# A change to a kernel

A Trainium2 kernel in Tile for eight cores. Each change is traced through the code before it is run; then its result is given, and at the end why.

## The inputs

From the reference program:

~~~python
D_MODEL = 1024
BATCH = 1
SEQ = 1024
DEPTH = 1
GRID_W = 64
CTX_LEN = 256
A_HEAD_DIM = 64
A_HEADS = D_MODEL // A_HEAD_DIM
A_WIDTH = A_HEADS * A_HEAD_DIM
A_DECAY_LORA = 64
A_ICLR_LORA = 64
A_CONV = 3
R_QK_DIM = 256
R_HEADS = D_MODEL // R_QK_DIM
R_V_DIM = 2 * R_QK_DIM
R_QK_WIDTH = R_HEADS * R_QK_DIM
R_V_WIDTH = R_HEADS * R_V_DIM
R_CHUNK = 128
ROPE_BASE = 10000.0
NORM_EPS = 1e-6
A_GN_EPS = 64e-5
R_GN_EPS = 1e-5
L2_EPS = 1e-12
IN_SIZES = (3 * A_WIDTH, A_WIDTH, 2 * A_DECAY_LORA, 2 * A_ICLR_LORA,
            R_QK_WIDTH, R_QK_WIDTH, R_V_WIDTH, R_V_WIDTH, D_MODEL, D_MODEL)
N_IN = sum(IN_SIZES)
kernel_name = 'hybrid_rwkv7_retention_prefix_block'
_first_inputs = setup_float32
_narrow_inputs = setup_float32
~~~

The reference program's inputs, by name, type and shape, before any split over the cores:

~~~text
x: bfloat16 [1, 1024, 1024]
c: bfloat16 [1, 1024]
ctx: bfloat16 [1, 256, 1024]
c_ctx: bfloat16 [1024]
norm_w: bfloat16 [1, 1024]
ada_w: bfloat16 [1, 1024, 3072]
ada_b: bfloat16 [1, 3072]
w_in: bfloat16 [1, 1024, 12544]
a_conv: bfloat16 [1, 3, 3072]
a_w_up: bfloat16 [1, 2, 64, 1024]
a_w0: bfloat16 [1, 2, 1024]
a_a_up: bfloat16 [1, 2, 64, 1024]
a_a0: bfloat16 [1, 2, 1024]
a_k_k: bfloat16 [1, 1024]
a_k_a: bfloat16 [1, 1024]
a_r_k: bfloat16 [1, 16, 64]
a_ln_w: bfloat16 [1, 1024]
a_ln_b: bfloat16 [1, 1024]
a_w_out: bfloat16 [1, 1024, 1024]
r_decay: bfloat16 [1, 2, 4]
r_ln_w: bfloat16 [1, 2048]
r_ln_b: bfloat16 [1, 2048]
r_w_out: bfloat16 [1, 2048, 1024]
w_out: bfloat16 [1, 1024, 1024]
final_norm_w: bfloat16 [1024]
~~~

## The kernel

This version passes the check below. Parts that the changes do not touch are left out, as marked.

~~~python
import numpy as np
import ml_dtypes
import concourse.bass as bass
import concourse.tile as tile
from concourse import mybir
F32 = mybir.dt.float32
BF = mybir.dt.bfloat16
I32 = mybir.dt.int32
A = mybir.ActivationFunctionType
O = mybir.AluOpType
GROUPS = [list(range(8))]
E05 = float(np.exp(-0.5))
NK = 8
FILL = {'pm': 3.5, 'prep': 6.5, 'gram': 3.0, 'bkt': 1.0, 'inv': 0.9, 'bon': 1.0, 'x': 1.0, 'mt': 0.9, 'ov': 0.6, 'chain': 0.5, 'out': 1.0, 'out2': 3.2, 'pn': 1.0}
def input_shard_spec():
    every = ("core_a", "core_b", "hbm")
    return {
        "x": (None, every, None),
        "ctx": (None, every, None),
        "ada_w": (None, None, every),
        "ada_b": (None, every),
    }
def _consts():
    p = np.arange(128)[:, None] % 64
    c = np.arange(64)[None, :]
    ms = [(p < c) * 1.0, (p <= c) * 1.0, (p < c) * -1.0, (p <= c) * -1.0,
          (p > c) * 1.0, (p >= c) * 1.0, (p > c) * -1.0, (p >= c) * -1.0]
    masks = np.stack(ms + [(p == c) * 1.0], 1)
    t = np.arange(1024)
    f = 10000.0 ** (-np.arange(64, dtype=np.float32) / np.float32(64))
    ang = np.concatenate([f[:, None] * (t // 64)[None], f[:, None] * (t % 64)[None]], 0)
    rope = np.stack([np.cos(ang), np.sin(ang)], 1)
    pp = np.arange(128)
    sq = np.zeros((128, 4, 128))
    sq[:, 0] = np.eye(128)
    sq[:, 1] = (pp[:, None] // 64) == (pp[None] // 64)
    sq[:, 2] = 1.0
    sq[:, 3] = sq[:, 0] - sq[:, 1] / 64
    b = lambda a: np.ascontiguousarray(a.astype(ml_dtypes.bfloat16))
    par = np.arange(8) % 2
    sc = np.stack([256.0 + 384 * par, 1024.0 - 384 * par, -512.0 * par], 1).astype(np.float32)
    return b(masks), b(rope), b(sq), np.ascontiguousarray(sc)
def kernel(tc, ins, outs):
    nc = tc.nc
    V, S, G, PE = nc.vector, nc.scalar, nc.gpsimd, nc.tensor
    pid = nc.partition_id()
    hid = pid // 2
    par = pid % 2
    masks_d, rope_d, sq_d, off_d = [nc.inline_tensor(a, name=n) for a, n in zip(_consts(), ("cmasks", "crope", "csq", "coff"))]
    import contextlib
    with contextlib.ExitStack() as es:
        sb = es.enter_context(tc.sbuf_pool(name="sb", bufs=1))
        psm = es.enter_context(tc.psum_pool(name="psm", bufs=3))
        psr = es.enter_context(tc.psum_pool(name="psr", bufs=5))
        es.enter_context(tc.manual_schedule(engines={mybir.EngineType.PE}))
        cnt = [0]
        def T(shape, dt=BF, name=None, tag=None, bufs=None, pool=None):
            cnt[0] += 1
            kw = {}
            if tag: kw["tag"] = tag
            if bufs: kw["bufs"] = bufs
            return (pool or sb).tile(shape, dt, name=f"{name or tag}_{cnt[0]}", **kw)
        def H(i, shape=(128, 1280), dt=BF):
            return T(list(shape), dt, tag=f"h{i}")
        def Fs(i, shape=(128, 1280)):
            return T(list(shape), F32, tag=f"f{i}")
        def MM():
            return T([128, 512], F32, tag="mm", pool=psm)
        def RW(dt=F32):
            return T([128, 512] if dt == F32 else [128, 1024], dt, tag="rw", pool=psr)
        def bc(ap, shape):
            return ap.to_broadcast(shape)
        mhalf = T([128, 1], F32, name="mhalf")
        G.memset(mhalf[:], -0.5)
        def rsqrt(src, n, scale, eps):
            y = T([128, n], F32, tag=f"ny{n}", bufs=2)
            if n <= 2:
                V.tensor_scalar(out=y[:], in0=src, scalar1=scale, scalar2=eps, op0=O.mult, op1=O.add)
                G.tensor_tensor(out=y[:], in0=y[:], in1=bc(mhalf[:], [128, n]), op=O.pow)
                return y
            x = T([128, n], F32, tag=f"nx{n}", bufs=2)
            t = T([128, n], F32, tag=f"nt{n}", bufs=2)
            V.tensor_scalar(out=x[:], in0=src, scalar1=scale, scalar2=eps, op0=O.mult, op1=O.add)
            V.tensor_scalar(out=y[:].bitcast(I32), in0=x[:].bitcast(I32), scalar1=-0.5, scalar2=float(0x5F3759DF), op0=O.mult, op1=O.add)
            for _ in range(2):
                V.tensor_tensor(out=t[:], in0=x[:], in1=y[:], op=O.mult)
                V.scalar_tensor_tensor(out=t[:], in0=t[:], scalar=-0.5, in1=y[:], op0=O.mult, op1=O.mult)
                V.scalar_tensor_tensor(out=y[:], in0=t[:], scalar=1.5, in1=y[:], op0=O.add, op1=O.mult)
            return y
        def gather(pieces, stream=None):
            with tc.collective(replica_groups=GROUPS, shared_outs=[o for o, _ in pieces], sems=len(pieces), stream=stream) as cc:
                incs = [cc.remote_dma_broadcast_einops(o, i, remote_sem=sm, repeat="R p f -> S p R f") for (o, i), sm in zip(pieces, cc.sems)]
                for (o, _), sm, inc in zip(pieces, cc.sems, incs):
                    cc.wait_inc(sm, inc, acquire=[o])
        def alltoall(out, in_, stream=None):
            with tc.collective(replica_groups=GROUPS, shared_outs=[out], sems=1, stream=stream) as cc:
                (recv,) = cc.sems
                inc = cc.remote_dma_broadcast_einops(out, in_, remote_sem=recv, rearrange="R p S f -> S p R f")
                cc.wait_inc(recv, inc, acquire=[out])
        with tc.manual_schedule(engines={mybir.EngineType.DVE, mybir.EngineType.Activation, mybir.EngineType.Pool, mybir.EngineType.SP}):
# ... lines 101 to 121 left out
            def wtile(tag, n):
                return T([128, n * NK], tag=tag)
            def wload(t, o, parts, hold=None):
                n = sum(w for _, w in parts)
                v = t[:, NK * o:NK * (o + n)].rearrange("p (k n) -> p k n", k=NK)
                o = 0
                if hold is not None:
                    st = min(w for _, w in parts)
                    S.copy(out=v[0:1, 0, 0:n:st], in_=bc(hold, [1, n // st]))
                for off, w in parts:
                    dst = v[:, :, o:o + w]
                    nc.sync.dma_start(out=dst, in_=win[:, :, bass.ds(off, w)] if not isinstance(off, int) else win[:, :, off:off + w])
                    o += w
                return v
            w10 = wtile("W10", 640)
            wk = wload(w10, 0, [(pid * 128 + 1024, 128)])
            wup = T([128, 128], name="wup")
            aup = T([128, 128], name="aup")
            for j in range(3):
                nc.sync.dma_start(out=rowsL[3 * j:3 * j + 3, :], in_=ins["a_conv"][0, j, :].rearrange("(q c) -> q c", q=3)[:, mine])
            nc.sync.dma_start(out=rowsL[9:11, :], in_=ins["a_w0"][0][:, mine])
            nc.sync.dma_start(out=rowsL[11:13, :], in_=ins["a_a0"][0][:, mine])
            for i, n in ((13, "a_k_k"), (14, "a_k_a"), (16, "a_ln_w"), (17, "a_ln_b")):
                nc.sync.dma_start(out=rowsL[i:i + 1, :], in_=ins[n][:, mine])
            nc.sync.dma_start(out=rowsL[15:16, :], in_=row(ins["a_r_k"][0].rearrange("h c -> (h c)")[mine]))
            nc.sync.dma_start(out=rowsL[18:34, :], in_=r128(ins["r_ln_w"][0]))
            nc.sync.dma_start(out=rowsL[34:50, :], in_=r128(ins["r_ln_b"][0]))
            fwB = T([128, 1024], name="fwB")
            ss = T([128, 2], F32, name="ss")
            warm = T([128, 1], F32, name="warm")
            V.memset(ss[:], 1024.0)
            S.activation(warm[:], ss[:, 0:1], A.Tanh)
            nc.scalar.dma_start(out=sqc[:], in_=sq_d[:, :, :])
            t11, t12 = T([128, 2048], F32, tag="AK"), T([128, 3072], F32, tag="RX")
            for d in range(2):
                G.dma_start(out=dec[:, d:d + 1], in_=ins["r_decay"][0, d:d + 1, :][:, bass.ds(hid, 1)].to_broadcast([128, 1]))
            offs = T([128, 3], F32, name="offs")
            G.dma_start(out=offs[:], in_=off_d[bass.ds(pid, 1), :].to_broadcast([128, 3]))
            vi = t11[:, 0:1408].bitcast(I32)
            G.iota(vi, pattern=[[1, 1408]], base=-384, channel_multiplier=-1)
            junk = H(2, [128, 1024])
            junk2 = H(4, [128, 1024])
            S.activation(junk[:], xt[:], A.Square, accum_out=ss[:, 0:1])
            V.scalar_tensor_tensor(out=junk2[0:32, :], in0=ct[:], scalar=1.0, in1=ct[:], op0=O.mult, op1=O.mult, accum_out=ss[0:32, 1:2])
            rs0 = rsqrt(ss[:], 2, 1.0 / 1024, 1e-6)
            vps = RW(BF)
            PE.transpose(vps[:, 0:16], rowsE[:], ident[0:16, 0:16])
            vE = T([128, 27], F32, name="vE")
            V.tensor_copy(out=vE[:, 0:16], in_=vps[:, 0:16])
            sg = T([128, 16], F32, name="sg")
            S.activation(sg[:], vE[:, 0:16], A.Tanh, scale=0.5)
            sc = T([128, 2, 8], name="sc")
            dgx = T([128, 160], name="dgx")
            V.tensor_scalar(out=dgx[:, 0:128], in0=ident, scalar1=rs0[:, 0:1], scalar2=None, op0=O.mult)
            V.tensor_scalar(out=dgx[0:32, 128:160], in0=ident[0:32, 0:32], scalar1=rs0[0:32, 1:2], scalar2=None, op0=O.mult)
            V.scalar_tensor_tensor(out=sc[:].rearrange("p a b -> p (a b)"), in0=sg[:], scalar=1.0, in1=vE[:, 0:16], op0=O.add, op1=O.mult)
            snd = H(3, [128, NK, 160])
            def xtr(hf):
                px, pc = RW(), RW()
                for k in range(4):
                    kk_ = 4 * hf + k
                    PE.matmul(px[:, 128 * k:128 * k + 128], lhsT=xt[:, 128 * kk_:128 * kk_ + 128], rhs=dgx[:, 0:128], start=True, stop=True)
                for k in range(4):
                    kk_ = 4 * hf + k
                    PE.matmul(pc[:, 32 * k:32 * k + 32], lhsT=ct[:, 128 * kk_:128 * kk_ + 128], rhs=dgx[0:32, 128:160], start=True, stop=True)
                S.copy(out=snd[:, 4 * hf:4 * hf + 4, 128:160], in_=pc[:, 0:128].rearrange("p (k t) -> p k t", k=4))
                V.tensor_copy(out=snd[:, 4 * hf:4 * hf + 4, 0:128], in_=px[:, 0:512].rearrange("p (k t) -> p k t", k=4))
            xtr(0)
            vps = RW(BF)
            PE.transpose(vps[:, 0:11], rowsM[:], ident[0:11, 0:11])
            V.tensor_copy(out=vE[:, 16:27], in_=vps[:, 0:11])
            pa = RW()
            for b in range(3):
                for k in range(NK):
                    PE.matmul(pa[:, 2 * b:2 * b + 2], lhsT=adw[:, k, 128 * b:128 * b + 128], rhs=sc[:, :, k], start=k == 0, stop=k == NK - 1)
            mo = T([128, 6], F32, name="mo")
            for b in range(3):
                V.tensor_scalar(out=mo[:, 2 * b:2 * b + 2], in0=pa[:, 2 * b:2 * b + 2], scalar1=0.5, scalar2=vE[:, 16 + b:17 + b], op0=O.mult, op1=O.add)
            modall = T([128, 8, 6], F32, name="modall")
            xtr(1)
            xall = T([128, 4, 8, 320], tag="A20")
            xp = [(xall[:, q], snd[:, 2 * q:2 * q + 2, :].rearrange("p k t -> p (k t)")) for q in range(4)]
            gather(xp[:1] + [(modall[:], mo[:])] + xp[1:])
            r2 = T([128, 4096], tag="Z")
            vtok = r2[:, 0:2560].rearrange("p (a t) -> p a t", a=5)
            Dt = r2[:, 2560:3968]
            Dc = T([128, 1024], tag="Dc")
            lg = T([128, 8], F32, name="lg")
            S.activation(lg[:, 0:2], dec[:], A.Exp)
            V.tensor_scalar(out=lg[:, 2:4], in0=lg[:, 0:2], scalar1=-1.0, scalar2=None, op0=O.mult)
            V.tensor_tensor(out=lg[:, 4:6], in0=lg[:, 2:4], in1=offs[:, 0:2], op=O.mult)
            vf = t12[:, 0:1408]
            tg = t12[:, 1408:2816]
            V.tensor_scalar(out=vf, in0=vi, scalar1=offs[:, 2:3], scalar2=None, op0=O.add)
            V.tensor_scalar(out=tg, in0=vf, scalar1=lg[:, 2:3], scalar2=None, op0=O.mult)
            S.copy(out=w10[0:1, 1024:1025], in_=xall[0:1, 0, 0, 0:1])
            wl = wload(w10, 128, [(4096, 256)])
            wr = wload(w10, 512, [(pid * 128, 128)])
            wv = wload(w10, 384, [(pid * 128 + 2048, 128)])
            nc.sync.dma_start(out=wup[:], in_=ins["a_w_up"][0].rearrange("d k c -> (d k) c")[:, mine])
            nc.sync.dma_start(out=aup[:], in_=ins["a_a_up"][0].rearrange("d k c -> (d k) c")[:, mine])
            masks = T([128, 9, 64], name="masks")
            nc.sync.dma_start(out=masks[:], in_=masks_d[:, :, :])
            w12 = wtile("W12", 1024)
            wkr = wload(w12, 0, [(hid * 256 + (5376 + 128 * a + 64 * b), 64) for b in range(2) for a in range(2)])
            mod = modall[:].rearrange("p r (j c) -> p (r j) c", j=3)
            s1 = T([128, 8, 2], F32, name="s1")
            V.scalar_tensor_tensor(out=s1[:], in0=mod[:, 8:16, :], scalar=1.0, in1=bc(vE[:, 19:27].unsqueeze(2), [128, 8, 2]), op0=O.add, op1=O.mult)
            sh = T([128, 8, 2], F32, name="sh")
            V.tensor_copy(out=sh[:], in_=mod[:, 0:8, :])
            gt = T([128, 8], F32, name="gt")
            V.tensor_scalar(out=gt[:], in0=mod[:, 16:24, 0], scalar1=0.25, scalar2=None, op0=O.mult)
            uT = T([128, NK, 1280], tag="U20")
            def modulate(ks):
                for k in ks:
                    for (o0, on, c0, cn_, b) in ((0, 1024, 0, 128, 0), (1024, 256, 128, 32, 1)):
                        dst = uT[:, k, o0:o0 + on].rearrange("p (r t) -> p r t", r=8)
                        src = xall[:, k // 2, :, 160 * (k % 2) + c0:160 * (k % 2) + c0 + cn_]
                        if k in (2, 6):
                            S.activation(dst, src, A.Identity, scale=s1[:, k, b:b + 1], bias=sh[:, k, b:b + 1])
                        else:
                            V.tensor_scalar(out=dst, in0=src, scalar1=s1[:, k, b:b + 1], scalar2=sh[:, k, b:b + 1], op0=O.mult, op1=O.add)
            modulate((0, 1, 2, 3, 4, 5, 6, 7))
            V.scalar_tensor_tensor(out=tg, in0=vf, scalar=lg[:, 1:2], in1=tg, op0=O.mult, op1=O.min)
            S.activation(Dt, tg, A.Exp)
            V.scalar_tensor_tensor(out=Dt, in0=vf, scalar=0.0, in1=Dt, op0=O.is_equal, op1=O.add)
            e1, e2 = T([128, 1024], tag="gB"), T([128, 1024], tag="gA")
            S.activation(e1[:], vf[:, 384:1408], A.Exp, scale=lg[:, 2:3], bias=lg[:, 4:5])
            S.activation(e2[:], vf[:, 384:1408], A.Exp, scale=lg[:, 1:2], bias=lg[:, 5:6])
            dga = H(6, [128, 8, 128])
            G.tensor_tensor(out=dga[:], in0=bc(ident.unsqueeze(1), [128, 8, 128]), in1=bc(gt[:].unsqueeze(2), [128, 8, 128]), op=O.mult)
            G.tensor_tensor(out=Dc[:], in0=e1[:], in1=e2[:], op=O.add)
        vec = T([128, 50], F32, name="vec")
        col = lambda i, n=1: vec[:, i:i + n]
        XR = [(0, 512), (512, 512)]
        ALLR = XR + [(1024, 256)]
        def projg(lhs, ranges, cb):
            for t0, tn in ranges:
                ps = MM()
                for k in range(NK):
                    PE.matmul(ps[:, 0:tn], lhsT=lhs(k), rhs=uT[:, k, t0:t0 + tn], start=k == 0, stop=k == NK - 1)
                    if k < NK - 1:
                        yield tn / 512 * 0.27
                cb(ps[:, 0:tn], t0, tn)
                yield tn / 512 * 0.27
        def proj(lhs, ranges, cb):
            pss = [MM() for _ in ranges]
            for kh in range(4):
                for (t0, tn), ps in zip(ranges, pss):
                    for k in range(2 * kh, 2 * kh + 2):
                        PE.matmul(ps[:, 0:tn], lhsT=lhs(k), rhs=uT[:, k, t0:t0 + tn], start=k == 0, stop=k == NK - 1)
            for (t0, tn), ps in zip(ranges, pss):
                r = cb(ps[:, 0:tn], t0, tn)
            return r
        seq = lambda t0: t0 + 256 if t0 < 1024 else t0 - 1024
        pad = lambda t0: t0 + 258 if t0 < 1024 else t0 - 1023
        done = set()
        sh_ = {}
        def need(flag):
            while flag not in done:
                yield -1
        def pause(n):
            for _ in range(n):
                yield -1
        def filler():
            def gate(wt, c0, dst, rng):
                def cb(ps, t0, tn):
                    th = T([128, 512], tag="gth", bufs=2)
                    S.activation(th[:], ps, A.Tanh, scale=0.5)
                    V.scalar_tensor_tensor(out=dst(t0), in0=th[:].rearrange("p (s t) -> p s t", t=128), scalar=1.0,
                                           in1=ps.rearrange("p (s t) -> p s t", t=128), op0=O.add, op1=O.mult)
                yield from projg(lambda k: wt[:, k, c0:c0 + 128], rng, cb)
            r1 = T([128, 3328], tag="AK")
            kT = r1[:, 0:1280].rearrange("p (a t) -> p a t", a=2)
            qT = r1[:, 1280:3328].rearrange("p (a t) -> p a t", a=2)
            rx = T([128, 6144], tag="RX")
            v2 = lambda o, n: rx[:, o:o + 2 * n].rearrange("p (a t) -> p a t", a=2)
            rope, ropek = v2(0, 1024), v2(4096, 512)
            nc.sync.dma_start(out=ropek, in_=rope_d[:, :, bass.ds(par * 512, 512)])
            nc.sync.dma_start(out=rope, in_=rope_d[:, :, :])
            krng = [(0, 512, par * 512), (512, 128, par * 128 + 1024)]
            qrng = [(0, 512, 0), (512, 512, 512)]
            for wt, dst, sc_, rng, n, rp, pre, m in ((wkr, kT, 1.0 / 16, krng, 512, ropek, v2(2048, 512), v2(3072, 512)),
                                                     (wq, qT, 1.0, qrng, 1024, rope, v2(2048, 1024), v2(4096, 1024))):
                for b in range(2):
                    for t0, tn, src in rng:
                        ps = MM()
                        for k in range(NK):
                            PE.matmul(ps[:, 0:tn], lhsT=wt[:, k, 128 * b:128 * b + 128], rhs=uT[:, k, bass.ds(src, tn)], start=k == 0, stop=k == NK - 1)
                            if k % 2 and k < NK - 1:
                                yield tn / 512 * 0.54
                        sh_["ev"] = S.mul(out=pre[:, b, t0:t0 + tn] if t0 < n else dst[:, b, t0:t0 + tn], in_=ps[:, 0:tn], mul=sc_)
                        yield tn / 512 * 0.54
                V.tensor_tensor(out=m[:, 0, :], in0=pre[:, 0, :], in1=rp[:, 0, :], op=O.mult)
                V.tensor_tensor(out=m[:, 1, :], in0=pre[:, 1, :], in1=rp[:, 1, :], op=O.mult)
                V.tensor_tensor(out=dst[:, 0, 0:n], in0=m[:, 0, :], in1=m[:, 1, :], op=O.subtract)
                V.tensor_tensor(out=m[:, 0, :], in0=pre[:, 0, :], in1=rp[:, 1, :], op=O.mult)
                V.tensor_tensor(out=m[:, 1, :], in0=pre[:, 1, :], in1=rp[:, 0, :], op=O.mult)
                V.tensor_tensor(out=dst[:, 1, 0:n], in0=m[:, 0, :], in1=m[:, 1, :], op=O.add)
            for tt in range(5):
                ps = MM()
                off = par * 512 + 128 * tt if tt < 4 else par * 128 + 1024
                for k in range(NK):
                    PE.matmul(ps[:], lhsT=uT[:, k, bass.ds(off, 128)], rhs=wv2[:, k, :], start=k == 0, stop=k == NK - 1)
                    if k % 2 and k < NK - 1:
                        yield 0.54
                sh_["ev"] = S.copy(out=vtok[:, tt, :], in_=ps[:])
                yield 0.54
            wR = ins["r_w_out"][0].rearrange("(k p) n -> p k n", p=128)
            wA = ins["a_w_out"][0].rearrange("(k p) n -> p k n", p=128)
            ST = T([128, 5, 1024], tag="W12")
            for J in range(5):
                for hf in range(2):
                    ps = MM()
                    for i in range(2):
                        PE.matmul(ps[:], lhsT=kT[:, i, 128 * J:128 * J + 128], rhs=qT[:, i, 512 * hf:512 * hf + 512], start=i == 0, stop=i == 1)
                    m = Dt[:, 384 + 512 * hf - 128 * J:384 + 512 * hf - 128 * J + 512] if J < 4 else Dc[:, 512 * hf:512 * hf + 512]
                    V.tensor_tensor(out=ST[:, J, 512 * hf:512 * hf + 512], in0=ps[:], in1=m, op=O.mult)
                    yield 0.54
# ... lines 341 to 349 left out
            wm = wload(rcv[:, 4096:6144], 0, [(pid * 128 + 10496, 128), (pid * 128 + 11520, 128)])
            wgt = wtile("Dc", 128)
            wg = wload(wgt, 0, [(pid * 128 + 3072, 128)])
            sor = T([128, 8, 4, 128], tag="AK")
# ... lines 354 to 368 left out
            nc.sync.dma_start(out=wRa[:], in_=wR[:, 4:8, :])
            gA = T([128, 8, 128], tag="gA")
            s1b = T([128, 8, 2, 128], tag="s1b")
            late = [gate(wg, 0, lambda t0: gA[:, t0 // 128:t0 // 128 + 4, :], [rg]) for rg in XR]
            late += [projg(lambda k, i=i: wm[:, k, 128 * i:128 * i + 128], [rg],
                           lambda ps, t0, tn, i=i: S.activation(s1b[:, t0 // 128:t0 // 128 + 4, i, :], ps.rearrange("p (s t) -> p s t", t=128), A.Tanh, scale=0.5))
                     for i in range(2) for rg in XR]
            yield from late[0]
            sh_["norm"] = norm(ror, rgr)
            yield from late[1]
            sh_["gA"] = gA
            yield from late[2]
            yield from need("bonv")
            gAf = gA[:].rearrange("p s t -> p (s t)")
            bonv = sh_["bonv"]
            done.add("gates")
# ... lines 385 to 412 left out
        def norm(ror, rgr):
# ... lines 414 to 428 left out
                    PE.matmul(ps[:, 128 * h:128 * h + 128], lhsT=ones, rhs=yd[:, h, i, :], start=i == 0, stop=i == 3)
            gw4 = gw[:].rearrange("p (h i) t -> p h i t", i=4)
            for h in range(4):
                V.scalar_tensor_tensor(out=yd[:, h], in0=bc(ps[:, 128 * h:128 * h + 128].unsqueeze(1), [128, 4, 128]), scalar=-1.0 / 512, in1=yd[:, h], op0=O.mult, op1=O.add)
                S.activation(y2[:, h], yd[:, h], A.Square)
                yield
                if h:
                    V.tensor_tensor(out=yd[:, h - 1], in0=yd[:, h - 1], in1=gw4[:, h - 1], op=O.mult)
            gb4 = gb.rearrange("p (h i) t -> p h i t", i=4)
            ps = MM()
            for h in range(4):
                for i in range(4):
                    PE.matmul(ps[:, h:h + 1], lhsT=y2[:, h, i, :], rhs=ones[:, 0:1], start=i == 0, stop=i == 3)
            rr4 = rsqrt(ps[:, 0:4], 4, 1.0 / 512, 1e-5)
            rB4 = T([128, 4, 128], tag="gth", bufs=2)
            V.tensor_copy(out=rB4[:], in_=bc(rr4[:].unsqueeze(2), [128, 4, 128]))
            V.tensor_tensor(out=yd[:, 3], in0=yd[:, 3], in1=gw4[:, 3], op=O.mult)
            for _ in range(4):
                yield
            ps = MM()
            for h in range(4):
                PE.matmul(ps[:, 128 * h:128 * h + 128], lhsT=rB4[:, h, :], rhs=ident, start=True, stop=True)
            rrr = T([128, 4, 128], tag="gth", bufs=2)
            S.copy(out=rrr[:], in_=ps[:].rearrange("p (h t) -> p h t", h=4))
            for h in range(4):
                E = G if h < 2 else V
                E.tensor_tensor(out=yd[:, h], in0=yd[:, h], in1=bc(rrr[:, h:h + 1, :], [128, 4, 128]), op=O.mult)
                E.tensor_tensor(out=yd[:, h], in0=yd[:, h], in1=gb4[:, h], op=O.add)
                if h == 1:
                    done.add("scl")
                if h:
                    yield
                    yield
        flr = filler()
        late_ok = lambda: "r1b" in sh_
        credit = [0.0]
        def fill(us, side=1):
            credit[0] += us
            if side and "norm" in sh_:
                next(sh_["norm"], None)
            while credit[0] > 0:
                c = next(flr, None)
                if c is None or c < 0:
                    credit[0] = 0.0
                    return
                credit[0] -= c
        def cproj(pre, wt, with_ctx=True):
            for a, b in ((0, 1), (257, 258), (1282, 1284)):
                G.memset(pre[:, a:b], 0.0)
            return proj(lambda k: wt[:, k, :], ALLR if with_ctx else XR, lambda ps, t0, tn: S.copy(out=pre[:, pad(t0):pad(t0) + tn], in_=ps))
        def taps(pre, y, q, with_ctx=True):
            for o0, i0, n in ([(0, 0, 256)] if with_ctx else []) + [(256, 257, 1024)]:
                dst = y[:, o0:o0 + n]
                V.tensor_scalar(out=dst, in0=pre[:, i0:i0 + n], scalar1=col(q), scalar2=None, op0=O.mult)
                for j in (1, 2):
                    V.scalar_tensor_tensor(out=dst, in0=pre[:, i0 + j:i0 + j + n], scalar=col(3 * j + q), in1=dst, op0=O.mult, op1=O.add)
        smask = H(8)
        G.memset(smask[:], 1.0)
        G.memset(smask[:].rearrange("p (c t) -> p c t", t=64)[:, :, 0:1], 0.0)
        kpre = H(12, [128, 1284])
        cproj(kpre, wk)
        lps = RW(BF)
        PE.transpose(lps[:, 0:50], rowsL[:], ident[0:50, 0:50])
        V.tensor_copy(out=vec[:], in_=lps[:, 0:50])
        hv = T([128, 8], F32, name="hv")
        V.tensor_scalar(out=hv[:, 0:4], in0=col(9, 4), scalar1=0.5, scalar2=None, op0=O.mult)
        V.tensor_scalar(out=hv[:, 4:5], in0=col(14), scalar1=0.5, scalar2=None, op0=O.mult)
        V.tensor_scalar(out=hv[:, 5:6], in0=col(14), scalar1=-0.5, scalar2=1.0, op0=O.mult, op1=O.add)
        kc = H(0)
        taps(kpre, kc, 1)
        sq = H(7)
        S.activation(sq[:], kc[:], A.Square, scale=col(13))
        pl = RW()
        for i in range(2):
            for o0, on, off in ((0, 128, pid * 128), (128, 32, pid * 32 + 1024)):
                for k in range(NK):
                    PE.matmul(pl[:, 160 * i + o0:160 * i + o0 + on], lhsT=wl[:, k, 128 * i:128 * i + 128], rhs=uT[:, k, bass.ds(off, on)], start=k == 0, stop=k == NK - 1)
        los = H(5, [128, 2, 160])
        S.activation(los[:, 0, :], pl[:, 0:160], A.Tanh)
        S.copy(out=los[:, 1, :], in_=pl[:, 160:320])
        hold = los[0:1, 1, 0:1]
        wq = wload(w12, 256, [(hid * 256 + (4352 + 128 * a + 64 * b), 64) for b in range(2) for a in range(2)], hold)
        wv2 = wload(w12, 512, [(hid * 512 + 6400, 512)], hold)
        nc.sync.dma_start(out=fwB[:], in_=row(ins["final_norm_w"][:]).to_broadcast([128, 1024]))
        loa = T([128, 8, 2, 160], tag="f2")
        gather([(loa[:].rearrange("p r a t -> p r (a t)"), los[:].rearrange("p a t -> p (a t)"))], stream="l")
        SS, TA = [None] * 2, [None] * 2
        ch = lambda ap: ap.rearrange("p (c t) -> p c t", t=64)
        KB = T([128, 8, 1280], tag="KB")
        KR, BK, PC, kds, PP = [], [], [], [], []
        def prep_mm(d):
            if d == 0:
                SS[0] = (Fs(0), Fs(1))
            else:
                rx = T([128, 2560], F32, tag="A20")
                SS[1] = (rx[:, 0:1280], rx[:, 1280:2560])
            TA[d] = H(11 if d == 0 else 7)
            s, cs = SS[d]
            for i, (wt, dst, hc) in enumerate(((wup, s, d), (aup, TA[d], 2 + d))):
                for r0, rn, a0, an in ((0, 8, 128, 32), (0, 4, 0, 128), (4, 4, 0, 128)):
                    tn = rn * an
                    o0 = 0 if an == 32 else 256 + 128 * r0
                    ps = RW()
                    PE.matmul(ps[:, 0:tn].rearrange("p (r t) -> p r t", r=rn), lhsT=wt[64 * d:64 * d + 64, :], rhs=loa[64 * d:64 * d + 64, r0:r0 + rn, i, a0:a0 + an], start=True, stop=True)
                    S.activation(dst[:, o0:o0 + tn], ps[:, 0:tn], A.Tanh, scale=0.5, bias=hv[:, hc:hc + 1])
                if i == 0:
                    (V if d == 0 else G).tensor_scalar(out=s[:], in0=s[:], scalar1=0.5, scalar2=0.5, op0=O.mult, op1=O.add)
            st = slice(None) if d == 0 else slice(None, None, -1)
            V.tensor_tensor_scan(out=cs[:, st], data0=smask[:], data1=s[:, st], initial=0.0, op0=O.mult, op1=O.add)
        def prep_ex(d):
            s, cs = SS[d]
            P = H(9 if d == 0 else 13, [128, 20, 66])
            p0, e0 = (1, 0) if d == 0 else (0, 1)
            G.memset(P[:, :, 0:1] if d == 0 else P[:, :, 64:65], 1.0)
            S.activation(P[:, :, p0:p0 + 64], ch(cs[:]), A.Exp, scale=-E05)
            pc_ = T([128, 20], F32, name="PC")
            Pi = H(10 if d == 0 else 6)
            S.activation(Pi[:], cs[:], A.Exp, scale=E05)
            S.activation(pc_[:], ch(cs[:])[:, :, 63 if d == 0 else 0], A.Exp, scale=-E05)
            kd = H(4 + d)
            G.tensor_scalar(out=kd[:], in0=TA[d][:], scalar1=hv[:, 4:5], scalar2=hv[:, 5:6], op0=O.mult, op1=O.add)
            G.tensor_scalar(out=TA[d][:], in0=TA[d][:], scalar1=0.5, scalar2=0.5, op0=O.mult, op1=O.add)
            PP.append((P, Pi, p0, e0))
            PC.append(pc_), kds.append(kd)
        pre2 = T([128, 2, 1284], tag="W11")
        rpre, vpre = pre2[:, 0, :], pre2[:, 1, :]
        cproj(rpre, wr, False)
        gB = T([128, 1024], tag="gB")
        sh_["gB"] = gB
        for hf in range(2):
            ps = RW()
            for k in range(4):
                PE.matmul(ps[:, 128 * k:128 * k + 128], lhsT=ones, rhs=dga[:, 4 * hf + k, :], start=True, stop=True)
            S.copy(out=gB[:, 512 * hf:512 * hf + 512], in_=ps[:])
        fill(FILL['pn'])
        prep_mm(0)
        fill(FILL['pn'])
        pn = RW()
        for c in range(10):
            PE.matmul(pn[:, 2 * c:2 * c + 2], lhsT=sq[:, 128 * c:128 * c + 128], rhs=sel2, start=True, stop=True)
        def spread(rs, n, dst):
            V.tensor_copy(out=dst[:].rearrange("p (c t) -> p c t", t=64), in_=bc(rs[:].unsqueeze(2), [128, n, 64]))
        rk = rsqrt(pn[:, 0:20], 20, 1.0, 1e-12)
        rsB = H(13)
        spread(rk, 20, rsB)
        cproj(vpre, wv)
        kk = H(1)
        for c0, n in ((0, 4), (4, 4), (8, 2)):
            ps = RW()
            for i in range(n):
                PE.matmul(ps[:, 128 * i:128 * i + 128], lhsT=rsB[:, 128 * (c0 + i):128 * (c0 + i) + 128], rhs=ident, start=True, stop=True)
            sl = slice(128 * c0, 128 * (c0 + n))
            V.scalar_tensor_tensor(out=kk[:, sl], in0=kc[:, sl], scalar=col(13), in1=ps[:, 0:128 * n], op0=O.mult, op1=O.mult)
        rc = H(3)
        def prep_el(d):
            P, Pi, p0, e0 = PP[d]
            ta, kd = TA[d], kds[d]
            kr = KB[:, 4 * d:4 * d + 2, :]
            bk = KB[:, 4 * d + 2:4 * d + 4, :]
            V.tensor_tensor(out=ta[:], in0=ta[:], in1=kk[:], op=O.mult)
            V.tensor_tensor(out=kd[:], in0=kd[:], in1=kc[:], op=O.mult)
            V.tensor_tensor(out=ch(kr[:, 0, :]), in0=ch(kk[:]), in1=P[:, :, e0:e0 + 64], op=O.mult)
            V.tensor_tensor(out=bk[:, 0, :], in0=ta[:], in1=Pi[:], op=O.mult)
            if d == 0:
                taps(rpre, rc, 0, False)
            V.tensor_tensor(out=ch(kr[:, 1, :])[:, 4:20, :], in0=ch(rc[:])[:, 4:20, :], in1=P[:, 4:20, p0:p0 + 64], op=O.mult)
            end = V.tensor_tensor(out=bk[:, 1, :], in0=kd[:], in1=Pi[:], op=O.mult)
            KR.append(kr), BK.append(bk)
            return end
        fill(FILL["pm"])
        with tc.issue_after(sh_["ev"].ins):
            prep_ex(0)
        fill(FILL["pm"])
        prep_mm(1)
        prep_el(0)
        fill(FILL["prep"])
        with tc.issue_after(sh_["ev"].ins):
            prep_ex(1)
        w11 = T([128, 2560], tag="f0")
        sh_["wgr"] = (wload(w11, 0, [(pid * 256 + 8448, 256)]),)
        done.add("wgr")
        vt = T([128, 10, 128], name="vt")
        def transp(src, dst, eng, neg=False):
            for g0 in (0, 5):
                ps = RW(BF)
                for i in range(5):
                    PE.transpose(ps[:, 128 * i:128 * i + 128], src(g0 + i), ident)
                v = ps[:, 0:640].rearrange("p (c n) -> p c n", n=128)
                if neg:
                    S.mul(out=dst(g0), in_=v, mul=-1.0)
                elif eng is V:
                    V.tensor_copy(out=dst(g0), in_=v)
                else:
                    S.copy(out=dst(g0), in_=v)
        Z, nB, Kt, X, E_, Mt, Nn, hist = [], [], [], [], [], [], [], []
        def bk_transp(d):
            b_, k_ = H(d, [128, 10, 128]), H(8 + d, [128, 10, 128])
            transp(lambda c: BK[d][:, 0, 128 * c:128 * c + 128], lambda g0: b_[:, g0:g0 + 5, :], S, neg=True)
            transp(lambda c: BK[d][:, 1, 128 * c:128 * c + 128], lambda g0: k_[:, g0:g0 + 5, :], S)
            nB.append(b_), Kt.append(k_)
        groups = [((d, h), [(d, h, cp) for cp in range(2, 10)]) for d in range(2) for h in range(2)]
        groups.insert(2, ("c", [(d, h, cp) for h in range(2) for d in range(2) for cp in range(2)]))
        J64 = [slice(0, 64), slice(64, 128)]
        NR, AK, MC = {}, {}, {}
        inv = T([128, 10240], tag="A20")
        akt = T([128, 4608], tag="W10")
        io, ao = [0], [0]
        def cut(t, o, n, **kw):
            a = t[:, o[0]:o[0] + n]
            o[0] += n
            return a
        def evac_mask(dst, src, mi, n, w):
            V.tensor_tensor(out=dst, in0=src, in1=bc(masks[:, mi:mi + w, :].unsqueeze(1), [128, n, w, 64]), op=O.mult)
        vc = H(2)
        for gi, (key, slots) in enumerate(groups):
            if gi == 1:
                end1 = prep_el(1)
            w = 1 if key == "c" else 2
            NR[key] = cut(inv, io, 512 * (w + 1)).rearrange("p (s a t) -> p s a t", a=w + 1, t=64)
            AK[key] = cut(akt, ao, 512 * w).rearrange("p (s a t) -> p s a t", a=w, t=64)
            MC[key] = cut(inv, io, 512).rearrange("p (s t) -> p s t", t=64)
            for q in (0, 4):
                for kind, dst in ((0, NR[key]), (1, AK[key])):
                    ps = RW()
                    pv = ps[:, 0:256 * w].rearrange("p (s a t) -> p s a t", a=w, t=64)
                    for si in range(4):
# ... lines 655 to 689 left out
            gl = V.tensor_tensor(out=NR[key][:, :, 1, :], in0=NR[key][:, :, 0, :], in1=bc(masks[:, 8:9, :], [128, 8, 64]), op=O.add)
            fill(FILL["gram"])
            if key in ((0, 1), (1, 1)):
                bk_transp(key[0])
                fill(FILL["bkt"])
        with tc.issue_after(gl.ins):
            taps(vpre, vc, 2)
        ci = 0
        for lvl in range(6):
            last = lvl == 5
            for key, slots in groups:
# ... lines 701 to 710 left out
                if not last:
                    pm = RW()
                    for si in range(8):
                        for j in range(2):
                            PE.matmul(pm[J64[j], 64 * si:64 * si + 64], lhsT=nt[J64[j], si, 0, :], rhs=m[J64[j], si, :], start=True, stop=True)
                for q, pv in zip((0, 4), pq):
                    if lvl:
# ... lines 718 to 720 left out
                if not last:
                    if ci % 5 < 2:
                        V.tensor_copy(out=m[:], in_=pm[:].rearrange("p (s t) -> p s t", t=64))
                    else:
                        S.copy(out=m[:], in_=pm[:].rearrange("p (s t) -> p s t", t=64))
                if ci % 5 in (1, 4):
                    fill(FILL["inv"])
                ci += 1
            if lvl == 0:
                transp(lambda c: vc[:, 128 * c:128 * c + 128], lambda g0: vt[:, g0:g0 + 5, :], S)
        bon = H(6, [128, 1024])
        bonv = H(7, [128, 1024])
        G.tensor_tensor(out=bon[:], in0=kds[0][:, 256:1280], in1=kds[1][:, 256:1280], op=O.add)
        with tc.issue_after(tail.ins):
            V.scalar_tensor_tensor(out=bon[:], in0=rc[:, 256:1280], scalar=col(15), in1=bon[:], op0=O.mult, op1=O.mult)
        fill(FILL["bon"])
        for t0, tn in XR:
            ps = RW()
            PE.matmul(ps[:], lhsT=bd1, rhs=bon[:, t0:t0 + tn], start=True, stop=True)
            V.tensor_tensor(out=bonv[:, t0:t0 + tn], in0=ps[:], in1=vc[:, 256 + t0:256 + t0 + tn], op=O.mult)
        sh_["bonv"] = bonv
        done.add("bonv")
        while not late_ok():
            fill(1.0)
        zt = T([128, 5120], tag="W11")
        for d in range(2):
# ... lines 747 to 758 left out
        for key, slots in groups:
# ... lines 760 to 768 left out
            else:
                d, h = key
                S.copy(out=Z[d][:, 2:10, h, 1, :], in_=ps[:].rearrange("p (c t) -> p c t", t=64))
            fill(FILL['x'])
            for q in (0, 4):
                ps = RW()
# ... lines 775 to 783 left out
                else:
                    d, h = key
                    S.copy(out=X[d][:, 2 + q:6 + q, h], in_=pv)
        fill(FILL['x'])
        for d in range(2):
            for c0, n in ((0, 2), (2, 8)):
                for j in range(2):
# ... lines 791 to 798 left out
                    S.copy(out=Mt[d][:, c0:c0 + n, j, :], in_=ps[:, 0:64 * n].rearrange("p (c t) -> p c t", t=64))
                    fill(FILL['mt'])
                    ps = RW()
                    for i in range(n):
# ... lines 803 to 807 left out
                    if c0 == 2:
# ... lines 809 to 812 left out
                        V.tensor_tensor(out=E_[d][:, :, j, :], in0=ps[:].rearrange("p (c t) -> p c t", t=64),
                                        in1=KR[d][:, 1, 256:1280].rearrange("p (c j t) -> p c j t", j=2, t=64)[:, :, j, :], op=O.add)
        ov = Fs(2, [128, 8, 2, 64])
        for j in range(2):
            ps = RW()
            for i in range(8):
                cp = i + 2
                for h in range(2):
                    for d in range(2):
                        PE.matmul(ps[J64[h], 64 * i:64 * i + 64], lhsT=vt[J64[j], cp, 64 * h:64 * h + 64], rhs=AK[(d, h)][J64[j], i, 1, :], start=d == 0, stop=False)
                        PE.matmul(ps[J64[h], 64 * i:64 * i + 64], lhsT=X[d][J64[j], cp, h, 1, :], rhs=NR[(d, h)][J64[j], i, 2, :], start=False, stop=d == 1)
            S.copy(out=ov[:, :, j, :], in_=ps[:].rearrange("p (c t) -> p c t", t=64))
            fill(FILL['ov'])
        sh_["wRcd"] = wRcd = [H(i, [128, 1024]) for i in (6, 0)]
        for i in range(2):
# ... lines 828 to 835 left out
        for i in range(19):
            if "scl" in done and nscl < 8:
                G.tensor_tensor(out=woF[:, nscl, :], in0=woF[:, nscl, :], in1=sh_["gB"][:], op=O.mult)
                nscl += 1
            for d in range(2):
# ... lines 841 to 848 left out
                if d:
                    fill(FILL['chain'])
        while "gates" not in done:
            credit[0] += 1.0
            fill(1.0)
        gAf = sh_["gA"][:].rearrange("p s t -> p (s t)")
        for _ in sh_["norm"]:
            pass
# ... lines 857 to 873 left out
        for hf in range(2):
            V.tensor_tensor(out=ob[:, 4 * hf:4 * hf + 4], in0=po[hf][:].rearrange("p (c j t) -> p c j t", j=2, t=64), in1=ov[:, 4 * hf:4 * hf + 4], op=O.add)
        for hf, (t0, tn) in enumerate(XR):
            ps = RW()
            PE.matmul(ps[:], lhsT=cen, rhs=obf[:, t0:t0 + tn], start=True, stop=True)
            S.activation(d2[:, t0:t0 + tn], ps[:], A.Square)
            V.tensor_tensor(out=dw[:, t0:t0 + tn], in0=ps[:], in1=gAf[:, t0:t0 + tn], op=O.mult)
        fill(FILL['out'])
        pn = RW()
        for c in range(8):
            PE.matmul(pn[:, 2 * c:2 * c + 2], lhsT=d2[:, 128 * c:128 * c + 128], rhs=sel2, start=True, stop=True)
        rA_ = rsqrt(pn[:, 0:16], 16, 1.0 / 64, 64e-5)
        spread(rA_, 16, rB)
        fill(FILL['out2'])
        for hf, (t0, tn) in enumerate(XR):
            ps = RW()
# ... lines 890 to 896 left out
        for _ in flr:
            pass
        gB, mg, r1b, woA = sh_['gB'], sh_['mg'], sh_['r1b'], sh_['woA']
        mT = H(1, [128, 8, 128])
        for hf in range(2):
# ... lines 902 to 909 left out
        while nscl < 8:
            G.tensor_tensor(out=woF[:, nscl, :], in0=woF[:, nscl, :], in1=gB[:], op=O.mult)
            nscl += 1
        fs = T([128, 4], F32, name="fs")
# ... lines 914 to 916 left out
        CUT = [(256 * i, 256) for i in range(4)]
# ... lines 918 to 950 left out
~~~

## The check

Each version is built for the chip and then run in the instruction-level simulator with its race detector on. The run must end, and the outputs must be finite and agree with the reference within bounds. A version can fail by a data race, a semaphore race, a deadlock, NaN or inf, wrong values, a read of memory that it has not written, or a refusal by the build. The simulator fills memory that was never written with NaN and refuses most reads of bytes that still belong to an earlier tile. Tile gives a tile its slot at its first write; tiles of one tag take their slots in the order in which the code first writes them, while other ready work may be reordered; a deadlock over slots is found when the kernel is built.

## Change 1, to the kernel above

~~~diff
--- before.py
+++ after.py
@@ -245,12 +245,8 @@
             V.scalar_tensor_tensor(out=tg, in0=vf, scalar=lg[:, 1:2], in1=tg, op0=O.mult, op1=O.min)
             S.activation(Dt, tg, A.Exp)
             V.scalar_tensor_tensor(out=Dt, in0=vf, scalar=0.0, in1=Dt, op0=O.is_equal, op1=O.add)
-            e1, e2 = T([128, 1024], tag="gB"), T([128, 1024], tag="gA")
-            S.activation(e1[:], vf[:, 384:1408], A.Exp, scale=lg[:, 2:3], bias=lg[:, 4:5])
-            S.activation(e2[:], vf[:, 384:1408], A.Exp, scale=lg[:, 1:2], bias=lg[:, 5:6])
             dga = H(6, [128, 8, 128])
             G.tensor_tensor(out=dga[:], in0=bc(ident.unsqueeze(1), [128, 8, 128]), in1=bc(gt[:].unsqueeze(2), [128, 8, 128]), op=O.mult)
-            G.tensor_tensor(out=Dc[:], in0=e1[:], in1=e2[:], op=O.add)
         vec = T([128, 50], F32, name="vec")
         col = lambda i, n=1: vec[:, i:i + n]
         XR = [(0, 512), (512, 512)]
@@ -506,6 +502,10 @@
         los = H(5, [128, 2, 160])
         S.activation(los[:, 0, :], pl[:, 0:160], A.Tanh)
         S.copy(out=los[:, 1, :], in_=pl[:, 160:320])
+        e1, e2 = H(2, [128, 1024]), T([128, 1024], tag="gA")
+        S.activation(e1[:], vf[:, 384:1408], A.Exp, scale=lg[:, 2:3], bias=lg[:, 4:5])
+        S.activation(e2[:], vf[:, 384:1408], A.Exp, scale=lg[:, 1:2], bias=lg[:, 5:6])
+        G.tensor_tensor(out=Dc[:], in0=e1[:], in1=e2[:], op=O.add)
         hold = los[0:1, 1, 0:1]
         wq = wload(w12, 256, [(hid * 256 + (4352 + 128 * a + 64 * b), 64) for b in range(2) for a in range(2)], hold)
         wv2 = wload(w12, 512, [(hid * 512 + 6400, 512)], hold)
@@ -562,7 +562,6 @@
             S.copy(out=gB[:, 512 * hf:512 * hf + 512], in_=ps[:])
         fill(FILL['pn'])
         prep_mm(0)
-        fill(FILL['pn'])
         pn = RW()
         for c in range(10):
             PE.matmul(pn[:, 2 * c:2 * c + 2], lhsT=sq[:, 128 * c:128 * c + 128], rhs=sel2, start=True, stop=True)
~~~

### Trace

1. The diff by hunk.
   - Hunk 1: removes the `e1, e2` tiles (tags `gB`, `gA`), two ACT `Exp` activations and the Pool add into `Dc` from the end of the block under `manual_schedule` for DVE, Activation, Pool and SP.
   - Hunk 2: re-adds them after `los` is filled, with `e1` now `H(2, [128, 1024])`, tag `h2`. It reads `vf` (tag `RX`) and `lg`, and writes `Dc` (tag `Dc`).
   - Hunk 3: removes one `fill(FILL['pn'])`, between `prep_mm(0)` and `pn = RW()`. This touches `credit`, the suspension point of `filler`, and the PE order over tag `mm` (`psm`, `bufs=3`).

2. Hunk 1, waits removed with the block. `e1` no longer occupies `gB`, so the later `gB = T([128, 1024], tag="gB")` takes its slot without waiting. `dga` does not read `e1` or `e2`. `Dc` loses its early write; the only printed read of it is in the filler's `ST` loop at `J == 4`, `Dc[:, 512 * hf:...]`, traced after the first `fill`. Hunk 2 precedes that, so the bytes are written under that name first.

3. Hunk 2, is `vf` still owned by `t12` when it is read? The next printed `RX` tile is `rx = T([128, 6144], tag="RX")` in `filler`, which runs only from the first `next(flr, None)`. That call is in `fill(FILL['pn'])` after the `gB` copies, later than hunk 2. The DMA into `ropek` therefore waits for both `Exp` reads. `vf` has 1408 columns and `384:1408` gives 1024, matching `e1`. `lg` columns 1, 2, 4 and 5 are written by then.

4. Hunk 2, tag `h2`. The printed tiles are `junk` (1024 bf16), `e1` (1024), then `vc = H(2)` (1280). `junk` has only its ACT write, so its release depends on nothing later. `vc` is first written by `taps(vpre, vc, 2)`, after the Pool add. `e2` in `gA` precedes the filler's `gA`; `Dc` precedes `wgt`. The Pool add takes two bf16 SBUF operands, with no PSUM. The ops now sit outside the inner manual schedule, so Tile may order them, but their dependencies all run backwards in the code. No fault here.

5. Hunk 3, the filler's position. `credit` starts at 0 and `norm` is not in `sh_`. First `fill`: credit 1.0. The filler enters its first range `(0, 512, ...)`, takes `ps = MM()` and issues k=0,1. `k % 2 and k < NK - 1` yields 512/512 × 0.54, leaving 0.46. k=2,3 follow, leaving −0.08, and the loop stops. At that point `ps` has been written by four of eight matmuls; k=4 to 7 and `sh_["ev"] = S.mul(...)` are still ahead.

6. What did the removed line do? In the old code, credit −0.08 + 1.0 = 0.92. k=4,5 leave 0.38; k=6,7, the `S.mul` and its yield leave −0.16. The accumulation was complete and its reader traced before the next projection. In the new code the filler stays suspended after k=3.

7. Is `sh_["ev"]` missing at `prep_ex(0)`? `fill(FILL["pm"])` gives −0.08 + 3.5 = 3.42; k=5 leaves 2.88, and the evacuation sets `ev` before the yield that leaves 2.34. The key exists, so there is no `KeyError`.

8. What uses `mm` while the filler's tile is open? `prep_mm(0)` and `pn` use `RW`, from `psr`. Then `cproj(vpre, wv)` keeps `with_ctx=True`, so `proj` runs over `ALLR`: `pss = [MM() for _ in ranges]` makes three tiles. In `for kh in range(4)`, kh=0 writes range 0 (k=0,1), range 1 and range 2 before any range finishes.

9. Slots by hand. Call the three slots of `psm` s0, s1, s2. The filler's tile holds one, say s0, since its release needs `S.mul`, which needs its k=7. Once the two `rpre` tiles are evacuated, `pss[0]` takes s1 and `pss[1]` takes s2. `pss[2]` is first written at kh=0 and needs a fourth slot. s1 and s2 are released only after the `S.copy` evacuations, which need kh=3. s0 needs the filler's k=4 to 7, which are traced in `fill(FILL["pm"])`, after `cproj(vpre, wv)`.

10. Can PE reorder around this? PE is under `tc.manual_schedule(engines={mybir.EngineType.PE})`, so its order is the code's order. The Trainium skill's TensorE page likewise says matmuls start and complete in program order, with only weight loads pulled ahead. The first matmul into `pss[2]` stands ahead of every matmul that could free a slot, and waits for one of them: a cycle. The omitted filler lines come after this point and cannot alter it.

11. Weighing. The moved `Exp` block closes at the `RX` and `h2` orders. The removed fill leaves a half-accumulated `mm` tile open across a projection that needs all three slots, which is certain on every schedule. The forecast is a slot deadlock, found when the kernel is built.

Verdict before the run: it deadlocks (chance of passing: 3 in 100).

### Result

The version deadlocked.

~~~text
concourse.bass_interp.DeadlockException: Deadlock detected!
Tile RX_253_2109 (needed by I-2111, InstRemoteDMABroadcastHostgenTriggerAnt from kernel.py::96) is waiting for a slot of tag 'RX' of pool 'sb' (bufs=1); all of that tag's slots are held by RX_70_448.
Tile Z_315_2620 (needed by I-2621, InstDMACopy from kernel.py::364) is waiting for a slot of tag 'Z' of pool 'sb' (bufs=1); all of that tag's slots are held by Z_37_250.
Tile U20_373_3328 (needed by I-3333, InstDMACopy from kernel.py::389) is waiting for a slot of tag 'U20' of pool 'sb' (bufs=1); all of that tag's slots are held by U20_45_277.
Tile mm_88_508 (needed by I-513, InstMatmult from kernel.py::268) is waiting for a slot of tag 'mm' of pool 'psm' (bufs=3); all of that tag's slots are held by mm_71_451, mm_86_506, mm_87_507.
Tile h13_114_685 (needed by I-686, InstMemset from kernel.py::542) is waiting for a slot of tag 'h13' of pool 'sb' (bufs=1); all of that tag's slots are held by h13_85_501.
If the tiles on a line above must be live at the same time, raise bufs= for their tag or give some of them another tag.
Core 0, ins I-514, InstMatmult from kernel.py::268 deadlocked waiting for instruction I-513, InstMatmult from kernel.py::268 to start in instruction I-514
Core 0, ins I-515, InstMatmult from kernel.py::268 deadlocked waiting for instruction I-514, InstMatmult from kernel.py::268 to start in instruction I-515
Core 0, ins I-521, InstMatmult from kernel.py::268 deadlocked waiting for instruction I-516, InstMatmult from kernels/tile_own_1
~~~

## Trying a fix

Step 9: mm_71_451 is the filler's open tile, mm_86_506 and mm_87_507 are vpre's first two, and mm_88_508 (I-513, line 268) the third; the message's end is cut. Deleting the second fill did this. Funding both steps from the remaining fill closes the tile before cproj.

~~~diff
--- before.py
+++ after.py
@@ -561,5 +561,5 @@
                 PE.matmul(ps[:, 128 * k:128 * k + 128], lhsT=ones, rhs=dga[:, 4 * hf + k, :], start=True, stop=True)
             S.copy(out=gB[:, 512 * hf:512 * hf + 512], in_=ps[:])
-        fill(FILL['pn'])
+        fill(2 * FILL['pn'])
         prep_mm(0)
         pn = RW()
~~~

Credit 2.0 less four steps of 0.54 is -0.16, the old balance, so k=7 and S.mul are traced before vpre asks for three mm slots. The evacuation now precedes prep_mm(0) and waits for RX, whose earlier readers, the moved Exp operations included, all stand before it. The moved block's h2 and Dc lifetimes, partly behind left-out lines, are the main remaining risk; a pass is likely. Chance of passing: 88 in 100.

The patched version passed the check.

The run confirms that funding the filler through its evacuation before `cproj(vpre, wv)` cures the slot cycle, and that the moved `Exp` block passes the check with it; the patched version was not run on a chip. The patch keeps the move and the single `fill`. It gives up the interleaving: k=4 to 7 of the filler's first range now stand ahead of the `prep_mm(0)` matmuls instead of after them.

## Why change 1 failed

The rule that decides the case is that a tile of `psm` keeps its slot until its reader is done, while `tc.manual_schedule(engines={mybir.EngineType.PE})` fixes the PE order. It comes from the code and the message. Before the change, the second `fill` raised the credit to 0.92 and carried it down to −0.16, past the evacuation, so all three slots could open for `proj`.

On a chip. The build stops while the instructions are being ordered, so no program exists and nothing reaches a chip.

The trace in hindsight. The right cause was reached before the run. Steps 5, 9 and 10 decided it and hold: the credit of −0.08, the fourth slot needed at kh=0, and PE in code order.

Steps 5 to 10 lean on no line left out. Steps 2 to 4 speak of the printed tiles alone, and the first message could not settle them, because the build stopped before anything ran. The patched version keeps the moved `Exp` block in place and passes, which bears out their finding for the check.

To carry over. When a change removes or moves a credit-driven `fill` of a generator that opens PSUM tiles, recount the credit to see whether the generator is suspended between `MM()` and its evacuation, then count the pool's slots needed by the next code in the fixed PE order.
